# Moving the merged-branch transpose for three of four output quarters from TensorE to VectorE 32×32 blocks plus Pool DMAs

A Trainium2 kernel in raw Bass, reviewed for correctness before it was run.

## The reference

~~~python
import math
import jax, jax.numpy as jnp
from jax import lax
import numpy as np
D_MODEL = 2048
BATCH = 1
SEQ = 256
DEPTH = 1
SB_HEADS = 4
SB_HEAD_DIM = 256
SB_WIDTH = SB_HEADS * SB_HEAD_DIM
Q_BLOCK = 128
K_BLOCK = 128
GM_GROUPS = 4
GM_CHUNK = 128
GM_WIDTH = 512
GM_GROUP_DIM = GM_WIDTH // GM_GROUPS
S5_WIDTH = 512
S5_GROUP_DIM = 16
S5_GROUPS = S5_WIDTH // S5_GROUP_DIM
S5_STATE = 64
S5_DT_MIN = 1e-3
S5_DT_MAX = 1e-1
N_BRANCH = 3
MEM_LEN = 256
X_HEADS = 4
X_HEAD_DIM = 128
X_WIDTH = X_HEADS * X_HEAD_DIM
FFN_HIDDEN = ((8 * D_MODEL + 3 * 256 - 1) // (3 * 256)) * 256
RMS_EPS = 1e-6
OFF_Q = SB_WIDTH
OFF_K = OFF_Q + SB_WIDTH
OFF_V = OFF_K + SB_WIDTH
OFF_GM = OFF_V + 2 * GM_WIDTH
OFF_S5 = OFF_GM + S5_WIDTH
N_IN = OFF_S5 + N_BRANCH * D_MODEL
kernel_name = "hybrid_sb_gmlp_s5_gated_block"
def rms_norm(x, gain):
    xf = x.astype(jnp.float32)
    y = xf * lax.rsqrt(jnp.mean(xf * xf, axis=-1, keepdims=True) + RMS_EPS)
    return (y * gain.astype(jnp.float32)).astype(x.dtype)
def stick_breaking_attention(q, k, v):
    b, h, s, dh = q.shape
    nb = s // Q_BLOCK
    scale = dh ** -0.5
    kb_idx = jnp.arange(K_BLOCK)
    u_strict = (kb_idx[:, None] > kb_idx[None, :]).astype(jnp.float32)
    outs = []
    for i in range(nb):
        klen = (i + 1) * Q_BLOCK
        nkb = klen // K_BLOCK
        qi = q[:, :, i * Q_BLOCK:(i + 1) * Q_BLOCK]
        ki = k[:, :, :klen]
        vi = v[:, :, :klen]
        z = jnp.einsum('bhqd,bhkd->bhqk', qi, ki, preferred_element_type=jnp.float32) * scale
        qpos = i * Q_BLOCK + jnp.arange(Q_BLOCK)
        mask = jnp.arange(klen)[None, :] < qpos[:, None]
        ls_neg = jax.nn.log_sigmoid(-z)
        log_1m = jnp.where(mask, ls_neg, 0.0).reshape(b, h, Q_BLOCK, nkb, K_BLOCK)
        local = jnp.einsum('bhqcj,js->bhqcs', log_1m, u_strict)
        blk = jnp.sum(log_1m, axis=-1)
        c_idx = jnp.arange(nkb)
        m_strict = (c_idx[:, None] > c_idx[None, :]).astype(jnp.float32)
        carry = jnp.einsum('bhqc,cd->bhqd', blk, m_strict)
        log_w = (z + ls_neg).reshape(b, h, Q_BLOCK, nkb, K_BLOCK) + local + carry[..., None]
        w = jnp.where(mask, jnp.exp(log_w.reshape(b, h, Q_BLOCK, klen)), 0.0)
        o = jnp.einsum('bhqk,bhkd->bhqd', w.astype(v.dtype), vi, preferred_element_type=jnp.float32)
        outs.append(o.astype(v.dtype))
    return jnp.concatenate(outs, axis=2)
def spatial_gating(uv, v_gain, w_s, b_s):
    u, v = jnp.split(uv, 2, axis=-1)
    v = rms_norm(v, v_gain)
    b, s, _ = v.shape
    vc = v.reshape(b, s // GM_CHUNK, GM_CHUNK, GM_GROUPS, GM_GROUP_DIM)
    causal = jnp.tril(jnp.ones((GM_CHUNK, GM_CHUNK), dtype=bool))
    w = jnp.where(causal[None], w_s, 0.0).astype(v.dtype)
    mixed = jnp.einsum('gts,bcsgd->bctgd', w, vc) + b_s.T.astype(v.dtype)[None, None, :, :, None]
    return u * mixed.reshape(b, s, GM_WIDTH)
def _ssm_combine(left, right):
    a1r, a1i, b1r, b1i = left
    a2r, a2i, b2r, b2i = right
    return (a2r * a1r - a2i * a1i,
            a2r * a1i + a2i * a1r,
            a2r * b1r - a2i * b1i + b2r,
            a2r * b1i + a2i * b1r + b2i)
def s5_layer(u, lam_re, lam_im, log_dt, b_re, b_im, c_re, c_im, d_skip, w_glu):
    bsz, s, _ = u.shape
    f32 = jnp.float32
    ug = u.reshape(bsz, s, S5_GROUPS, S5_GROUP_DIM).astype(f32)
    lr, li = lam_re.astype(f32), lam_im.astype(f32)
    dt = jnp.exp(log_dt.astype(f32))[:, None]
    mag = jnp.exp(lr * dt)
    a_re, a_im = mag * jnp.cos(li * dt), mag * jnp.sin(li * dt)
    den = lr * lr + li * li
    x_ = a_re - 1.0
    f_re = (x_ * lr + a_im * li) / den
    f_im = (a_im * lr - x_ * li) / den
    br, bi = b_re.astype(f32), b_im.astype(f32)
    bb_re = f_re[..., None] * br - f_im[..., None] * bi
    bb_im = f_re[..., None] * bi + f_im[..., None] * br
    bu_re = jnp.einsum('bsgc,gnc->bsgn', ug, bb_re)
    bu_im = jnp.einsum('bsgc,gnc->bsgn', ug, bb_im)
    shp = (1, s, S5_GROUPS, S5_STATE)
    ar = jnp.broadcast_to(a_re[None, None], shp)
    ai = jnp.broadcast_to(a_im[None, None], shp)
    _, _, x_re, x_im = lax.associative_scan(_ssm_combine, (ar, ai, bu_re, bu_im), axis=1)
    y = (jnp.einsum('bsgn,gcn->bsgc', x_re, c_re.astype(f32))
         - jnp.einsum('bsgn,gcn->bsgc', x_im, c_im.astype(f32))
         + d_skip.astype(f32).reshape(S5_GROUPS, S5_GROUP_DIM) * ug)
    y = jax.nn.gelu(y.reshape(bsz, s, S5_WIDTH)).astype(u.dtype)
    a, g = jnp.split(y @ w_glu, 2, axis=-1)
    return a * jax.nn.sigmoid(g)
def memory_cross_attention(h, mem_n, w_q, w_kv, w_o):
    b, s, _ = h.shape
    q = (h @ w_q).reshape(b, s, X_HEADS, X_HEAD_DIM)
    k, v = jnp.split(mem_n @ w_kv, 2, axis=-1)
    k = k.reshape(b, MEM_LEN, X_HEADS, X_HEAD_DIM)
    v = v.reshape(b, MEM_LEN, X_HEADS, X_HEAD_DIM)
    z = jnp.einsum('bshd,bmhd->bhsm', q, k, preferred_element_type=jnp.float32) * (X_HEAD_DIM ** -0.5)
    p = jax.nn.softmax(z, axis=-1).astype(v.dtype)
    o = jnp.einsum('bhsm,bmhd->bshd', p, v)
    return o.reshape(b, s, X_WIDTH) @ w_o
def setup_inputs(seed: int = 0) -> dict:
    key = jax.random.key(seed)
    ks = jax.random.split(key, 32)
    L, D = DEPTH, D_MODEL
    def nrm(k, shape, fan_in):
        return jax.random.normal(k, shape, jnp.float32) * (fan_in ** -0.5)
    def gain(k, shape):
        return 1.0 + 0.02 * jax.random.normal(k, shape, jnp.float32)
    n_idx = jnp.arange(S5_STATE, dtype=jnp.float32)
    return {
        "x": jax.random.normal(ks[0], (BATCH, SEQ, D), jnp.float32),
        "mem": jax.random.normal(ks[1], (BATCH, MEM_LEN, D), jnp.float32),
        "mix_pre_gain": gain(ks[2], (L, D)),
        "mix_post_gain": gain(ks[3], (L, D)),
        "w_in": nrm(ks[4], (L, D, N_IN), D),
        "gm_v_gain": gain(ks[5], (L, GM_WIDTH)),
        "gm_w_s": nrm(ks[6], (L, GM_GROUPS, GM_CHUNK, GM_CHUNK), GM_CHUNK),
        "gm_b_s": gain(ks[7], (L, GM_GROUPS, GM_CHUNK)),
        "s5_lam_re": -0.5 + 0.01 * jax.random.normal(ks[8], (L, S5_GROUPS, S5_STATE), jnp.float32),
        "s5_lam_im": jnp.pi * n_idx + 0.01 * jax.random.normal(ks[9], (L, S5_GROUPS, S5_STATE), jnp.float32),
        "s5_log_dt": jax.random.uniform(ks[10], (L, S5_GROUPS), jnp.float32,
                                        minval=math.log(S5_DT_MIN), maxval=math.log(S5_DT_MAX)),
        "s5_b_re": nrm(ks[11], (L, S5_GROUPS, S5_STATE, S5_GROUP_DIM), 2 * S5_GROUP_DIM),
        "s5_b_im": nrm(ks[12], (L, S5_GROUPS, S5_STATE, S5_GROUP_DIM), 2 * S5_GROUP_DIM),
        "s5_c_re": nrm(ks[13], (L, S5_GROUPS, S5_GROUP_DIM, S5_STATE), 2 * S5_STATE),
        "s5_c_im": nrm(ks[14], (L, S5_GROUPS, S5_GROUP_DIM, S5_STATE), 2 * S5_STATE),
        "s5_d": jax.random.normal(ks[15], (L, S5_WIDTH), jnp.float32),
        "s5_w_glu": nrm(ks[16], (L, S5_WIDTH, 2 * S5_WIDTH), S5_WIDTH),
        "w_br_a": nrm(ks[17], (L, SB_WIDTH, D), SB_WIDTH),
        "w_br_b": nrm(ks[18], (L, GM_WIDTH, D), GM_WIDTH),
        "w_br_c": nrm(ks[19], (L, S5_WIDTH, D), S5_WIDTH),
        "w_out": nrm(ks[20], (L, D, D), D),
        "xattn_pre_gain": gain(ks[21], (L, D)),
        "xattn_post_gain": gain(ks[22], (L, D)),
        "mem_gain": gain(ks[23], (L, D)),
        "w_xq": nrm(ks[24], (L, D, X_WIDTH), D),
        "w_xkv": nrm(ks[25], (L, D, 2 * X_WIDTH), D),
        "w_xo": nrm(ks[26], (L, X_WIDTH, D), X_WIDTH),
        "ffn_pre_gain": gain(ks[27], (L, D)),
        "ffn_post_gain": gain(ks[28], (L, D)),
        "w_ffn_in": nrm(ks[29], (L, D, 2 * FFN_HIDDEN), D),
        "w_ffn_out": nrm(ks[30], (L, FFN_HIDDEN, D), FFN_HIDDEN),
    }
def reference(x, mem, mix_pre_gain, mix_post_gain, w_in, gm_v_gain, gm_w_s, gm_b_s,
              s5_lam_re, s5_lam_im, s5_log_dt, s5_b_re, s5_b_im, s5_c_re, s5_c_im, s5_d,
              s5_w_glu, w_br_a, w_br_b, w_br_c, w_out, xattn_pre_gain, xattn_post_gain,
              mem_gain, w_xq, w_xkv, w_xo, ffn_pre_gain, ffn_post_gain, w_ffn_in, w_ffn_out):
    b, s, d = x.shape
    for l in range(DEPTH):
        h = rms_norm(x, mix_pre_gain[l])
        proj = h @ w_in[l]
        q, k, v, gm_uv, s5_u, gates = jnp.split(proj, [OFF_Q, OFF_K, OFF_V, OFF_GM, OFF_S5], axis=-1)
        to_heads = lambda t: t.reshape(b, s, SB_HEADS, SB_HEAD_DIM).transpose(0, 2, 1, 3)
        y_a = stick_breaking_attention(to_heads(q), to_heads(k), to_heads(v))
        y_a = y_a.transpose(0, 2, 1, 3).reshape(b, s, SB_WIDTH) @ w_br_a[l]
        y_b = spatial_gating(jax.nn.gelu(gm_uv), gm_v_gain[l], gm_w_s[l], gm_b_s[l]) @ w_br_b[l]
        y_c = s5_layer(s5_u, s5_lam_re[l], s5_lam_im[l], s5_log_dt[l], s5_b_re[l], s5_b_im[l],
                       s5_c_re[l], s5_c_im[l], s5_d[l], s5_w_glu[l]) @ w_br_c[l]
        g = jax.nn.sigmoid(gates).reshape(b, s, N_BRANCH, d)
        merged = g[:, :, 0] * y_a + g[:, :, 1] * y_b + g[:, :, 2] * y_c
        x = x + rms_norm(merged @ w_out[l], mix_post_gain[l])
        h = rms_norm(x, xattn_pre_gain[l])
        m = rms_norm(mem, mem_gain[l])
        x = x + rms_norm(memory_cross_attention(h, m, w_xq[l], w_xkv[l], w_xo[l]), xattn_post_gain[l])
        h = rms_norm(x, ffn_pre_gain[l])
        gt, up = jnp.split(h @ w_ffn_in[l], 2, axis=-1)
        x = x + rms_norm((jax.nn.silu(gt) * up) @ w_ffn_out[l], ffn_post_gain[l])
    return x
_drawn_inputs = setup_inputs
def setup_inputs(seed=0):
    import zlib
    import numpy as np
    out = dict(_drawn_inputs(seed))
    spreads = {}
    factors = {'mix_pre_gain': 2.837,
     'mix_post_gain': 3.756,
     'gm_v_gain': 8.0,
     'gm_b_s': 6.261,
     's5_lam_re': 64.0,
     's5_lam_im': 33.648,
     's5_log_dt': 34.648,
     's5_b_re': 46.504,
     's5_b_im': 46.784,
     's5_c_re': 46.2,
     's5_c_im': 47.792,
     'xattn_pre_gain': 4.467,
     'xattn_post_gain': 13.451,
     'mem_gain': 3.202,
     'ffn_pre_gain': 11.316,
     'ffn_post_gain': 21.761}
    for name, (base, spread) in spreads.items():
        noise = np.random.default_rng([zlib.crc32(name.encode()), seed]).standard_normal(out[name].shape)
        drawn = base * np.exp(spread * noise) if base else spread * noise
        out[name] = __import__('jax').numpy.asarray(drawn.astype(out[name].dtype))
    for name, factor in factors.items():
        out[name] = (out[name] * factor).astype(out[name].dtype)
    return out
~~~

## The kernel before

This version passed the check below.

Parts that the change does not touch are left out, as marked.

~~~python
from contextlib import ExitStack
import math
import concourse.bass as bass
from concourse import mybir
F32 = mybir.dt.float32
F32R = mybir.dt.float32r
BF16 = mybir.dt.bfloat16
ACT = mybir.ActivationFunctionType
ALU = mybir.AluOpType
AX = mybir.AxisListType
P = 128
HALVES = 2
SEQ = P * HALVES
D = 2048
NC = 512
KT = D // P
UK = 2
RING = 4
CU = KT // UK
HEADS, HDIM = 4, 256
GROUPS, GCHUNK = 4, 128
S5_PAIRS, S5_TILES = 16, 4
STATE, GCH = 64, 16
XHEADS, XDIM = 4, 128
FFN = 5632
OFF_GATES = 3072 + 1024 + 512
OFF_S5 = 3072 + 1024
EPS = 1e-6
U_S5, U_PRE, U_PROJ, U_MID, U_GLU, U_GATE = 0, 8, 32, 96, 104, 108
U_BR, U_OUT, U_MK, U_XQ, U_MV = 172, 204, 236, 244, 252
U_XO, U_FI, U_FO, U_END = 260, 268, 444, 532
G_S5, G_PRE, G_PROJ, G_MID, G_GLU, G_GATE, G_BR, G_OUT, G_MK, G_XQ, G_MV, G_XO, G_FI, G_FO = (
    0, 1, 4, 12, 13, 15, 23, 35, 39, 40, 41, 42, 46, 68)
T_GLU, T_BR, T_X1, T_X2 = 0, 2, 10, 18
N_X, N_GM, N_Y1, N_MEM, N_X1, N_Y2, N_X2, N_Y3 = range(8)
C_MIX, C_XAT, C_MEM, C_FFN, C_LRE, C_LIM, C_LDT, C_D, C_BS, C_END = 0, 16, 32, 48, 64, 80, 96, 112, 116, 120
TWO_PI = 2 * math.pi
PI_A = 6.28125
PI_B = 0.0019350051879882812
PI_C = TWO_PI - PI_A - PI_B
ROUND = 1.5 * 2 ** 23
PI_MAX = 3.1415925
class Chain:
    def __init__(self, engine, sem):
        self.engine, self.sem, self.count, self.offset = engine, sem, 0, 0
    def enter(self, reg, first, per):
# ... lines 47 to 51 left out
    def link(self, instruction):
        instruction.then_inc(self.sem, 1)
        self.count += 1
        self.engine.wait_ge(self.sem, self.offset + self.count)
def trunk(nc, units, x, x_t, mem, mem_t, columns, gm_ws_t, s5_b_t, s5_c_t, gm_v_gain,
          mix_post_gain, xattn_post_gain, ffn_post_gain, out):
    with ExitStack() as ctx:
        base = (nc.sbuf_base + 31) // 32 * 32
        KB = 1024
        def at(name, kb, shape, dt=F32):
            return nc.alloc_sbuf_tensor_at(name, [P] + shape, dt, offset=base + int(kb * KB))
        def ps(name, shape):
            return ctx.enter_context(nc.psum_tensor(name, shape, F32))
        def sem(name):
            return ctx.enter_context(nc.semaphore(name))
# ... lines 67 to 114 left out
        kT = at("kT", 188, [2, SEQ])
        z_sb = at("z_sb", 190, [384])
        ez = at("ez", 191.5, [384])
        lz = at("lz", 193, [384])
        sp = at("sp", 194.5, [384])
        zm = at("zm", 196, [384])
        wz = at("wz", 197.5, [384])
        ws_st = at("ws_st", 199, [P])
        wsT = at("wsT", 199.5, [P])
        yb = at("yb", 200, [HALVES, P])
        xres = at("xres", 180, [HALVES, D])
        mg = at("mg", 196, [HALVES, NC])
        mt = at("mt", 200, [NC])
        mT_hi = at("mT_hi", 80, [KT, SEQ], F32R)
        mT_lo = at("mT_lo", 96, [KT, SEQ], F32R)
        mq = at("mq", 140, [HALVES, D])
        m_raw = at("m_raw", 156, [KT, SEQ])
        yg = at("yg", 116, [HALVES, D])
        post_gain = at("post_gain", 132, [D])
        k_tok = at("k_tok", 140, [HALVES, XHEADS, XDIM])
        v_tok = at("v_tok", 144, [HALVES, XHEADS, XDIM])
        q_tok = at("q_tok", 148, [HALVES, XHEADS, XDIM])
        kxT = at("kxT", 152, [XHEADS, SEQ])
        qxT = at("qxT", 156, [XHEADS, SEQ])
        prob = at("prob", 160, [XHEADS, HALVES, SEQ])
# ... lines 140 to 191 left out
        qkv_staged, qk_turned, qT_ready, kT_ready, z_done, z_ready, l_ready = (
            sem("qkv_staged"), sem("qk_turned"), sem("qT_ready"), sem("kT_ready"), sem("z_done"),
            sem("z_ready"), sem("l_ready"))
        sp_ready, tail_done, lw_ready, w_exp, wz_ready, ya_done, ya_hi, ya_lo = (
            sem("sp_ready"), sem("tail_done"), sem("lw_ready"), sem("w_exp"), sem("wz_ready"),
            sem("ya_done"), sem("ya_hi"), sem("ya_lo"))
        ws_landed, wsT_ready, mixed_done, yb_ready, yb_turned, yb_hi, yb_lo = (
            sem("ws_landed"), sem("wsT_ready"), sem("mixed_done"), sem("yb_ready"),
            sem("yb_turned"), sem("yb_hi"), sem("yb_lo"))
        mg_ready, xres_landed, gain_landed, mq_landed, m_raw_landed, mq_squared = (
            sem("mg_ready"), sem("xres_landed"), sem("gain_landed"), sem("mq_landed"), sem("m_raw_landed"),
            sem("mq_squared"))
        h_blocked = sem("h_blocked")
        hT_turned, hT_hi_ready, hT_ready = sem("hT_turned"), sem("hT_hi_ready"), sem("hT_ready")
        squared, x1_ready, x2_ready = sem("squared"), sem("x1_ready"), sem("x2_ready")
        k_turned, kx_ready, q_turned, qx_ready = sem("k_turned"), sem("kx_ready"), sem("q_turned"), sem("qx_ready")
        xz_done, xmax_ready, xexp_done, xp_ready, p_turned, pT_ready, xo_done, xo_hi, xo_lo = (
            sem("xz_done"), sem("xmax_ready"), sem("xexp_done"), sem("xp_ready"), sem("p_turned"),
            sem("pT_ready"), sem("xo_done"), sem("xo_hi"), sem("xo_lo"))
        y3_scaled, out_ready, out1_ready, out_landed = (
            sem("y3_scaled"), sem("out_ready"), sem("out1_ready"), sem("out_landed"))
        block = ctx.enter_context(nc.Block())
        x_v = x[0].rearrange("(h p) d -> p h d", p=P)
        mem_v = mem[0].rearrange("(h p) d -> p h d", p=P)
        out_v = out[0].rearrange("(h p) d -> p h d", p=P)
        @block.sync
        def _(sp_):
            def load(u, slot):
                if not isinstance(u, int) or u >= RING:
                    sp_.wait_ge(lo_ready, u - (RING - 1))
                src = units[u] if isinstance(u, int) else units[bass.ds(u, 1)].rearrange("o p n -> (o p) n")
                sp_.dma_start(raw[:, slot].rearrange("p a b -> p (a b)"), src).then_inc(w_landed[slot], 16)
            def load_x_turned(j):
                ks = slice(UK * j, UK * (j + 1))
                sp_.dma_start(x_raw[:, ks], x_t[:, ks]).then_inc(xT_landed[j], 16)
            def load_x(n):
                sp_.dma_start(x_tok[:, :, n * NC:(n + 1) * NC], x_v[:, :, n * NC:(n + 1) * NC]).then_inc(x_landed[n], 16)
# ... lines 229 to 252 left out
        def _(pool):
# ... lines 254 to 268 left out
            g.memset(sinT[:, :, 0:1], 0.0).then_inc(table_seeded, 1)
            pool.wait_ge(x_landed[3], 16)
            g.dma_start(B_all[:], s5_b_t).then_inc(b_landed, 16)
            g.dma_start(C_all[:], s5_c_t).then_inc(c_landed, 16)
# ... lines 273 to 275 left out
            for h in range(HALVES):
                pool.wait_ge(acc_taken[h], G_S5 + 1)
            pool.wait_ge(b_landed, 16)
            stage_s5(0)
            with pool.Fori(1, S5_TILES) as i:
                pool.wait_ge(s5_turned, i)
                pool.wait_ge(s5_bu, i)
                stage_s5(i)
            def stage_head(i):
# ... lines 285 to 289 left out
            for h in range(HALVES):
                pool.wait_ge(acc_taken[h], G_MID)
            pool.wait_ge(gT_ready, 4)
            stage_head(0)
            load_ws(0)
            with pool.Fori(1, HEADS) as i:
                pool.wait_ge(ya_done, i)
                stage_head(i)
                pool.wait_ge(wsT_ready, i)
                load_ws(i)
            pool.wait_ge(yb_lo, 4)
            pool.wait_ge(ya_lo, 4)
            g.dma_start(xres[:], x_v).then_inc(xres_landed, 16)
            pool.wait_ge(mg_ready, 4)
            g.dma_start(m_raw[:], mem_t).then_inc(m_raw_landed, 16)
            g.dma_start(mq[:], mem_v).then_inc(mq_landed, 16)
            g.dma_start(post_gain[:], mix_post_gain[0:1].to_broadcast([P, D])).then_inc(gain_landed, 16)
            for h in range(HALVES):
                pool.wait_ge(acc_taken[h], G_OUT + 4)
            g.dma_start(post_gain[:], xattn_post_gain[0:1].to_broadcast([P, D])).then_inc(gain_landed, 16)
            def spread_blocks(i):
                pool.wait_ge(h_blocked, i)
                if i > 1:
                    pool.wait_ge(hT_ready, i - 1)
                for a in range(4):
                    for b in range(4):
                        g.dma_start(hT_st[32 * a:32 * a + 32, :, b].rearrange("p h k c -> p h (k c)"),
                                    h_blk[32 * b:32 * b + 32, :, a].rearrange("p h k c -> p h (k c)")).then_inc(hT_turned, 16)
            spread_blocks(1)
            for i in range(2, 12):
                spread_blocks(i)
            pool.wait_ge(unit_used, U_FO)
            g.dma_start(post_gain3[:], ffn_post_gain[0:1].to_broadcast([P, D])).then_inc(gain_landed, 16)
            for n in range(1, 4):
                pool.wait_ge(y3_scaled, n)
                q = slice(n * NC, (n + 1) * NC)
                g.tensor_tensor(xres[:, 1, q], xres[:, 1, q], yg3[:, 1, q], ALU.add).then_inc(out1_ready, 1)
        @block.scalar
        def _(act):
            own = Chain(act, act_own)
# ... lines 330 to 332 left out
            def split(ub, qb, j):
# ... lines 334 to 337 left out
                if not isinstance(u, int) or u >= RING:
                    act.wait_ge(unit_used, u - (RING - 1))
                a_.activation(w_hi[:, j % RING], raw[:, j % RING], ACT.Copy).then_inc(hi_ready, 1)
            def wait_acc(h, g, u_last):
                if h == 0:
                    act.wait_ge(acc0_full, g + 1)
                else:
                    act.wait_ge(unit_used, u_last + 1)
            def take(g, u_last, dst, func, norm=None, b=0):
                for h in range(HALVES):
                    wait_acc(h, g, u_last)
                    src = bank(b, h)
                    d = dst(h)
                    if len(d.shape) == 3:
                        src = src.rearrange("p (b c) -> p b c", c=P)
                    a_.activation(d, src, func, scale=r_of(norm, h) if norm is not None else 1.0).then_inc(acc_taken[h], 1)
            def square(g, u_last, n, col, before, b=0):
                for h in range(HALVES):
                    wait_acc(h, g, u_last)
                    a_.activation(junk[:], bank(b, h), ACT.Square,
                                  accum_out=ss[:, n % 4, h, bass.ds(col, 1)]).then_inc(squared, 1)
                    act.wait_ge(squared, before + (h + 1))
            def square_quarter(n, quarter, before):
                for h in range(HALVES):
                    a_.activation(junk[:], xres[:, h, quarter * NC:(quarter + 1) * NC], ACT.Square,
                                  accum_out=ss[:, n % 4, h, quarter:quarter + 1]).then_inc(squared, 1)
                    act.wait_ge(squared, before + h + 1)
            def turn_hi_parts(t, dst, k0, gain=None):
                for b in range(2):
                    act.wait_ge(turned, t + b + 1)
                    if gain is None:
                        last = a_.activation(dst[:, bass.ds(k0 + 2 * b, 2)].rearrange("p k t -> p (k t)"), tr[:, b], ACT.Copy)
                    else:
                        for k in range(2):
                            last = a_.activation(dst[:, bass.ds(k0 + (2 * b + k), 1)].rearrange("p k t -> p (k t)"),
                                                 tr[:, b, k * SEQ:(k + 1) * SEQ], ACT.Copy,
                                                 scale=cols[:, bass.ds(k0 + (gain + 2 * b + k), 1)])
                    last.then_inc(turn_hi, 1)
            def hidden_hi(i):
                act.wait_ge(hT_turned, i * 256)
                ks = bass.ds(i * 4 - 4, 4)
                a_.activation(hT_hi[:, ks].rearrange("p k (g c) -> p k g c", c=32),
                              hT_st[:].rearrange("p h b k c -> p k (h b) c"), ACT.Copy).then_inc(hT_hi_ready, 1)
            def root(n, k):
                act.wait_ge(inv_ready, k + 1)
                a_.activation(rstd[:, n], inv[:, n], ACT.Sqrt).then_inc(rstd_ready, 1)
            def preload(k, func):
                a_.activation(scrap[:, k:k + 1], halfpi[:], func)
            def hi_columns(dst, src, k, gain, ready):
                for kt in range(k, k + UK):
                    last = a_.activation(dst[:, kt], src[:, kt], ACT.Copy, scale=cols[:, gain + kt:gain + kt + 1])
                last.then_inc(ready, 1)
            def x_hi(j):
                act.wait_ge(xT_landed[j], 16)
                hi_columns(xT_hi, x_raw, UK * j, C_MIX, xT_hi_ready)
# ... lines 393 to 397 left out
            act.wait_ge(x0_landed, 16)
            a_.activation(xT_hi[:, 0], x_raw[:, 0], ACT.Copy, scale=cols[:, C_MIX:C_MIX + 1]).then_inc(first_hi, 1)
            act.wait_ge(w0_landed, 16)
            a_.activation(w_hi[:, 0, 0], raw[:, 0, 0], ACT.Copy).then_inc(first_hi, 1)
            act.wait_ge(xT_landed[0], 16)
            a_.activation(xT_hi[:, 1], x_raw[:, 1], ACT.Copy, scale=cols[:, C_MIX + 1:C_MIX + 2]).then_inc(xT_hi_ready, 1)
            act.wait_ge(w_landed[0], 16)
            a_.activation(w_hi[:, 0, 1], raw[:, 0, 1], ACT.Copy).then_inc(hi_ready, 1)
            for j in range(1, RING):
                x_hi(j)
# ... lines 408 to 441 left out
            with act.Fori(0, 4) as i:
                ub, qb = i * 16 + U_PROJ, i * 4 + U_PROJ // RING
                for j in range(16):
                    if j == 0:
                        act.wait_ge(s5_turned, i + 1)
                        a_.activation(uT[:], side[:, 0, 0:SEQ], ACT.Copy).then_inc(s5_uT, 1)
                    if j % CU == CU - 1:
                        c = j // CU
                        take(i * 2 + (G_PROJ + c), ub + j,
                             lambda h: proj[:, bass.ds(i * 8 + 4 * c, 4), h, :], ACT.Copy, N_X)
                    if j == 15:
                        act.wait_ge(s5_ysb, i + 1)
                        a_.activation(g_sb[:], y_sb[:], ACT.Gelu_apprx_tanh).then_inc(s5_gelu, 1)
                        act.wait_ge(s5_gelu, i + 1)
                        a_.activation(gT_hi[:, bass.ds(i, 1)].rearrange("p k t -> p (k t)"), g_sb[:], ACT.Copy).then_inc(gT_hi_ready, 1)
                    split(ub, qb, j + RING)
            def gelu_step(j):
# ... lines 459 to 477 left out
            with act.Fori(0, 4) as i:
                own.enter(i, 0, 2)
                def head_step(j):
                    if j == 1:
                        act.wait_ge(qk_turned, i + 1)
                        a_.activation(qT[:].rearrange("p a b -> p (a b)"), side[:, 0], ACT.Copy).then_inc(qT_ready, 1)
                    if j == 4:
                        act.wait_ge(z_done, i + 1)
                        a_.activation(z_sb[:], side[:, 2, 0:384], ACT.Copy, scale=HDIM ** -0.5).then_inc(z_ready, 1)
                        act.wait_ge(z_ready, i + 1)
                        own.link(a_.activation(ez[:], z_sb[:], ACT.Abs))
                        own.link(a_.activation(ez[:], ez[:], ACT.Exp, scale=-1.0))
                        a_.activation(lz[:], ez[:], ACT.Ln, bias=1.0).then_inc(l_ready, 1)
                    if j == 10:
                        act.wait_ge(yb_turned, i + 1)
                        a_.activation(ybT_hi[:, bass.ds(i, 1)].rearrange("p k t -> p (k t)"), side[:, 1, SEQ:], ACT.Copy).then_inc(yb_hi, 1)
                    if j == 9:
                        act.wait_ge(lw_ready, i + 1)
                        a_.activation(wz[:], zm[:], ACT.Exp).then_inc(w_exp, 1)
                    if j == 13:
                        act.wait_ge(ya_done, i + 1)
                        a_.activation(yaT_hi[:, bass.ds(i * 2, 2)].rearrange("p k t -> p (k t)"), side[:, 2], ACT.Copy).then_inc(ya_hi, 1)
                gate_chunks(i * 16 + U_GATE, i * 4 + U_GATE // RING, i * 2 + G_GATE, i * 2, 2, head_step)
                own.leave(4)
            def branches(i, before):
                ub, qb = i * 8 + U_BR, i * 2 + U_BR // RING
                for j in range(8):
                    if j == 1 and before:
                        turn_hi_parts(i * 2 + (T_BR - 2), xT_hi, i * 4 - 4)
                    if j == 2 and not before:
                        turn_hi_parts(T_GLU, ycT_hi, 0)
                    split(ub, qb, j + RING)
            branches(0, False)
            with act.Fori(1, 4) as i:
                branches(i, True)
            preload(1, ACT.Sqrt)
            for n in range(4):
                for j in range(CU):
                    if n == 0 and j == 2:
                        turn_hi_parts(T_BR + 6, xT_hi, 12)
                    if j == 4:
                        act.wait_ge(m_raw_landed, 16)
                        for k in (4 * n, 4 * n + UK):
                            hi_columns(mT_hi, m_raw, k, C_MEM, mT_hi_ready)
                    if j == 5:
                        act.wait_ge(mq_landed, 16)
                        q = slice(n * NC, (n + 1) * NC)
                        own.link(a_.activation(junk[:], mq[:, 0, q], ACT.Square, accum_out=ss[:, N_MEM % 4, 0, n:n + 1]))
                        a_.activation(junk[:], mq[:, 1, q], ACT.Square, accum_out=ss[:, N_MEM % 4, 1, n:n + 1]).then_inc(mq_squared, 1)
                        act.wait_ge(mq_squared, n + 1)
                    if j == 7:
                        square(G_OUT + n, U_OUT + CU * n + j, N_Y1, n, 2 * n + 2, n % 2)
# ... lines 530 to 541 left out
            for j in range(CU):
# ... lines 543 to 546 left out
                if j == 2:
                    act.wait_ge(k_turned, 1)
                    a_.activation(kxT[:, 0:2].rearrange("p a b -> p (a b)"), side[:, 0], ACT.Copy).then_inc(kx_ready, 1)
                if j == 5:
                    root(N_X1, 4)
# ... lines 552 to 562 left out
            for j in range(CU):
                if j == 0:
                    act.wait_ge(q_turned, 1)
                    a_.activation(qxT[:, 0:2].rearrange("p a b -> p (a b)"), side[:, 0], ACT.Copy).then_inc(qx_ready, 1)
                if j == 3:
                    act.wait_ge(xmax_ready, 1)
# ... lines 569 to 573 left out
                if j == 6:
                    for hd in range(2):
                        act.wait_ge(p_turned, hd + 1)
                        a_.activation(pT[:, hd].rearrange("p a b -> p (a b)"), side[:, hd], ACT.Copy).then_inc(pT_ready, 1)
                if j == 7:
                    take(G_MV, U_MV + j, lambda h: v_tok[:, h].rearrange("p a b -> p (a b)"), ACT.Copy, N_MEM)
                    for b in range(2):
                        act.wait_ge(xo_done, b + 1)
                        a_.activation(oT_hi[:, 2 * b:2 * b + 2].rearrange("p a b -> p (a b)"), tr[:, b], ACT.Copy).then_inc(xo_hi, 1)
                split(U_MV, U_MV // RING, j + RING)
            for j in range(8):
# ... lines 585 to 622 left out
            for n in range(1, 4):
                act.wait_ge(acc_taken[1], G_FO + (n + 1))
                q = slice(n * NC, (n + 1) * NC)
                a_.activation(yg3[:, 1, q], yg3[:, 1, q], ACT.Copy, scale=r_of(N_Y3, 1)).then_inc(y3_scaled, 1)
        @block.vector
        def _(dve):
            own = Chain(dve, dve_own)
            v_ = nc.vector
            def split(ub, j):
# ... lines 632 to 635 left out
                dve.wait_ge(hi_ready, u + 1)
                v_.tensor_tensor(w_lo[:, s], raw[:, s], w_hi[:, s].bitcast(F32), ALU.subtract).then_inc(lo_ready, 1)
            def wait_acc(h, g, u_last):
                if h == 0:
                    dve.wait_ge(acc0_full, g + 1)
                else:
                    dve.wait_ge(unit_used, u_last + 1)
            def turn_lo_parts(t, dst_hi, dst_lo, k0, gain=None, k0_gain=None):
                for b in range(2):
                    dve.wait_ge(turn_hi, t + b + 1)
                    if gain is None:
                        ks = bass.ds(k0 + 2 * b, 2)
                        last = v_.tensor_tensor(dst_lo[:, ks].rearrange("p k t -> p (k t)"), tr[:, b],
                                                dst_hi[:, ks].rearrange("p k t -> p (k t)").bitcast(F32), ALU.subtract)
                    else:
                        for k in range(2):
                            ks = bass.ds(k0 + (2 * b + k), 1)
                            last = v_.scalar_tensor_tensor(
                                dst_lo[:, ks].rearrange("p k t -> p (k t)"), tr[:, b, k * SEQ:(k + 1) * SEQ],
                                cols[:, bass.ds(k0 + (gain + 2 * b + k), 1)],
                                dst_hi[:, ks].rearrange("p k t -> p (k t)").bitcast(F32), ALU.mult, ALU.subtract)
                    last.then_inc(turn_lo, 1)
            def hidden_turn(i):
                for h in range(HALVES):
                    dve.wait_ge(acc_taken[h], i * 2 + G_FI)
                for h in range(HALVES):
                    last = v_.transpose(h_blk[:, h].rearrange("p a k c -> p k a c"),
                                        hb[:, h].rearrange("p (k a c) -> p k a c", k=4, a=4))
                last.then_inc(h_blocked, 1)
            def hidden_lo(i):
                dve.wait_ge(hT_hi_ready, i)
                ks = bass.ds(i * 4 - 4, 4)
                v_.tensor_tensor(hT_lo[:, ks].rearrange("p k (g c) -> p k g c", c=32),
                                 hT_st[:].rearrange("p h b k c -> p k (h b) c"),
                                 hT_hi[:, ks].rearrange("p k (g c) -> p k g c", c=32).bitcast(F32),
                                 ALU.subtract).then_inc(hT_ready, 1)
            def inverse(n, width, squares):
                if squares:
                    dve.wait_ge(squared, squares)
                parts = 1 if n == N_GM else 4
                own.link(v_.tensor_reduce(inv[:, n], ss[:, n % 4, :, 0:parts], AX.X, ALU.add))
                own.link(v_.tensor_scalar(inv[:, n], inv[:, n], 1.0 / width, EPS, ALU.mult, ALU.add))
                v_.reciprocal(inv[:, n], inv[:, n]).then_inc(inv_ready, 1)
            def gained(sq, dst, gain, col, b=0, norm=None):
                for h in range(HALVES):
                    dve.wait_ge(squared, sq + h)
                    if norm is not None and h == 1:
                        inverse(norm, D, 0)
                    v_.tensor_tensor(dst[:, h, bass.ds(col, NC)], bank(b, h), gain[:, bass.ds(col, NC)],
                                     ALU.mult).then_inc(acc_taken[h], 1)
            def residual(n, src, norm, ready, g_end):
                for h in range(HALVES):
                    if n == 3:
# ... lines 689 to 692 left out
                last.then_inc(ready, 1)
            def lo_columns(dst_hi, dst_lo, src, k, gain, hi_count, ready):
                dve.wait_ge(hi_count[0], hi_count[1])
                for kt in range(k, k + UK):
# ... lines 697 to 703 left out
            v_.scalar_tensor_tensor(xT_lo[:, 0], x_raw[:, 0], cols[:, C_MIX:C_MIX + 1], xT_hi[:, 0].bitcast(F32),
                                    ALU.mult, ALU.subtract).then_inc(first_lo, 1)
            dve.wait_ge(first_hi, 2)
            v_.tensor_tensor(w_lo[:, 0, 0], raw[:, 0, 0], w_hi[:, 0, 0].bitcast(F32), ALU.subtract).then_inc(first_lo, 1)
            dve.wait_ge(xT_hi_ready, 1)
            v_.scalar_tensor_tensor(xT_lo[:, 1], x_raw[:, 1], cols[:, C_MIX + 1:C_MIX + 2], xT_hi[:, 1].bitcast(F32),
                                    ALU.mult, ALU.subtract).then_inc(xT_lo_ready, 1)
            dve.wait_ge(hi_ready, 1)
            v_.tensor_tensor(w_lo[:, 0, 1], raw[:, 0, 1], w_hi[:, 0, 1].bitcast(F32), ALU.subtract).then_inc(lo_ready, 1)
            for j in range(1, RING):
                dve.wait_ge(xT_landed[j], 16)
# ... lines 715 to 754 left out
            def table_level(k, parts):
                L = 1 << k
# ... lines 757 to 817 left out
            with dve.Fori(0, 4) as i:
# ... lines 819 to 827 left out
                for j in range(16):
# ... lines 829 to 879 left out
                    if j == 15:
# ... lines 881 to 885 left out
                        v_.tensor_tensor(gT_lo[:, k1].rearrange("p k t -> p (k t)"), g_sb[:],
                                         gT_hi[:, k1].rearrange("p k t -> p (k t)").bitcast(F32), ALU.subtract).then_inc(gT_ready, 1)
                    split(ub, j + RING)
                own.leave(4)
# ... lines 890 to 906 left out
            with dve.Fori(0, 4) as i:
                own.enter(i, 0, 2)
                ub = i * 16 + U_GATE
                for j in range(16):
# ... lines 911 to 928 left out
                    if j == 8:
                        dve.wait_ge(tail_done, i + 1)
                        v_.tensor_tensor(zm[:], zm[:], side[:, 3, 0:384], ALU.subtract).then_inc(lw_ready, 1)
                    if j == 12:
                        dve.wait_ge(yb_hi, i + 1)
                        k1 = bass.ds(i, 1)
                        v_.tensor_tensor(ybT_lo[:, k1].rearrange("p k t -> p (k t)"), side[:, 1, SEQ:],
                                         ybT_hi[:, k1].rearrange("p k t -> p (k t)").bitcast(F32), ALU.subtract).then_inc(yb_lo, 1)
                    if j == 10:
                        dve.wait_ge(w_exp, i + 1)
                        v_.tensor_tensor(wz[:, 0:P], wz[:, 0:P], lt[:], ALU.mult)
                        v_.tensor_tensor(wz[:, SEQ:], wz[:, SEQ:], lt[:], ALU.mult).then_inc(wz_ready, 1)
                    if j == 14:
                        dve.wait_ge(ya_hi, i + 1)
                        k2 = bass.ds(i * 2, 2)
                        v_.tensor_tensor(yaT_lo[:, k2].rearrange("p k t -> p (k t)"), side[:, 2],
                                         yaT_hi[:, k2].rearrange("p k t -> p (k t)").bitcast(F32), ALU.subtract).then_inc(ya_lo, 1)
                    split(ub, j + RING)
                own.leave(4)
            def branches(i, before):
                ub = i * 8 + U_BR
                for j in range(8):
                    if j == 1 and before:
                        turn_lo_parts(i * 2 + (T_BR - 2), xT_hi, xT_lo, i * 4 - 4)
                    if j == 2 and not before:
                        turn_lo_parts(T_GLU, ycT_hi, ycT_lo, 0)
                    if j in (3, 5, 7):
                        br = (j - 3) // 2
                        for h in range(HALVES):
                            wait_acc(h, i * 3 + (G_BR + br), ub + j)
                            if br == 0 and h == 0:
                                dve.wait_ge(acc_taken[1], G_BR)
                            gate = gates[:, bass.ds(i + 4 * br, 1), h].rearrange("p o n -> p (o n)")
                            if br == 0:
                                v_.tensor_tensor(mg[:, h], bank(br, h), gate, ALU.mult).then_inc(acc_taken[h], 1)
                            else:
                                v_.tensor_tensor(mt[:], bank(br, h), gate, ALU.mult).then_inc(acc_taken[h], 1)
                                dve.wait_ge(acc_taken[h], i * 3 + (G_BR + br + 1))
                                last = v_.tensor_tensor(mg[:, h], mg[:, h], mt[:], ALU.add)
                                if br == 2 and h == 1:
                                    last.then_inc(mg_ready, 1)
                                    dve.wait_ge(mg_ready, i + 1)
                                else:
                                    own.link(last)
                    split(ub, j + RING)
            branches(0, False)
            with dve.Fori(1, 4) as i:
                own.enter(i, 1, 3)
                branches(i, True)
                own.leave(3)
            for n in range(4):
                for j in range(CU):
                    if n == 0 and j == 2:
                        turn_lo_parts(T_BR + 6, xT_hi, xT_lo, 12)
                    if j == 4:
                        dve.wait_ge(m_raw_landed, 16)
                        for b in range(2):
                            lo_columns(mT_hi, mT_lo, m_raw, 4 * n + UK * b, C_MEM, (mT_hi_ready, 2 * n + b + 1), mT_lo_ready)
                    if j == 7:
                        dve.wait_ge(gain_landed, 16)
                        gained(2 * n + 3, yg, post_gain, n * NC, n % 2, N_Y1 if n == 3 else None)
                    split(U_OUT, CU * n + j + RING)
            for j in range(CU):
                if j == 0:
                    dve.wait_ge(rstd_ready, 3)
                    dve.wait_ge(xres_landed, 16)
# ... lines 995 to 1011 left out
            MX, NB, SUM, INV = range(4)
            for j in range(CU):
# ... lines 1014 to 1031 left out
                if j == 7:
                    for b in range(2):
                        dve.wait_ge(xo_hi, b + 1)
                        v_.tensor_tensor(oT_lo[:, 2 * b:2 * b + 2].rearrange("p a b -> p (a b)"), tr[:, b],
                                         oT_hi[:, 2 * b:2 * b + 2].rearrange("p a b -> p (a b)").bitcast(F32), ALU.subtract).then_inc(xo_lo, 1)
                split(U_MV, j + RING)
            for j in range(8):
# ... lines 1039 to 1096 left out
        def _(pe):
# ... lines 1098 to 1203 left out
                            tt = pe.transpose(side[:, 1, SEQ + h * P:SEQ + (h + 1) * P], yb[:, h], ident[:])
                        tt.then_inc(yb_turned, 1)
                    if j == 12:
                        pe.wait_ge(wz_ready, i + 1)
                        for dc in range(2):
                            pe.matmul(side[:, 2, dc * SEQ:(dc + 1) * SEQ], v_st[:, dc, 0], wz[:, 0:SEQ], start=True, stop=False)
                            mm = pe.matmul(side[:, 2, dc * SEQ + P:(dc + 1) * SEQ], v_st[:, dc, 1], wz[:, SEQ:], start=False, stop=True)
                        mm.then_inc(ya_done, 1)
                for c in range(2):
                    chunk(i * 16 + U_GATE, CU * c, i * 2 + (G_GATE + c), CU, xT_hi, xT_lo, head_step, b=3 * c, lag=2)
            def branches(i, before):
                def step(j):
                    if j == 1 and before:
                        pe.wait_ge(mg_ready, i)
                        turn(i * 2 + (T_BR - 2), mg[:])
                    if j == 2 and not before:
                        for h in range(HALVES):
                            pe.wait_ge(acc_taken[h], G_BR)
                        turn(T_GLU, yc[:])
                ub = i * 8 + U_BR
                chunk(ub, 0, i * 3 + G_BR, 4, yaT_hi, yaT_lo, step, lag=3 if before else 2)
                chunk(ub, 4, i * 3 + (G_BR + 1), 2, ybT_hi, ybT_lo, b=1, lag=3)
                if not before:
                    pe.wait_ge(turn_lo, T_GLU + 2)
                chunk(ub, 6, i * 3 + (G_BR + 2), 2, ycT_hi, ycT_lo, b=2, lag=3)
            pe.wait_ge(ya_lo, 4)
            pe.wait_ge(yb_lo, 4)
            branches(0, False)
            with pe.Fori(1, 4) as i:
                branches(i, True)
            for n in range(4):
                def out_step(j):
                    if j == 1:
                        pe.wait_ge(mg_ready, 4)
                        turn(T_BR + 6, mg[:])
                if n == 0:
                    pe.wait_ge(turn_lo, T_BR + 6)
                chunk(U_OUT, CU * n, n + G_OUT, 6, xT_hi, xT_lo, out_step, last=False, b=n % 2, lag=2)
                if n == 0:
                    pe.wait_ge(turn_lo, T_BR + 8)
                chunk(U_OUT, CU * n + 6, n + G_OUT, 2, xT_hi, xT_lo, first=False, k0=6 * UK, b=n % 2)
            def x1_step(j):
                if 4 <= j < 8:
                    pe.wait_ge(x1_ready, j - 3)
                    turn(T_X1 + 2 * (j - 4), xres[:, :, (j - 4) * NC:(j - 3) * NC])
            def heads_turned(src, done):
                for b in range(2):
                    for hd in range(2 * b, 2 * b + 2):
                        for h in range(HALVES):
                            c = (hd % 2) * SEQ + h * P
                            tt = pe.transpose(side[:, b, c:c + P], src[:, h, hd], ident[:])
                    tt.then_inc(done, 1)
            pe.wait_ge(mT_lo_ready, 8)
            chunk(U_MK, 0, G_MK, CU, mT_hi, mT_lo, x1_step, lag=2)
# ... lines 1258 to 1262 left out
            for n in range(4):
                pe.wait_ge(turn_lo, T_X1 + 2 * n + 2)
                chunk(U_XQ, 2 * n, G_XQ, 2, xT_hi, xT_lo, k_step, first=(n == 0), last=(n == 3), k0=4 * n, b=2, lag=2)
            def soft_step(j):
# ... lines 1267 to 1305 left out
            for n in range(4):
                pe.wait_ge(turn_lo, T_X2 + 2 * n + 2)
                chunk(U_FI, 2 * n, G_FI, 2, xT_hi, xT_lo, first=(n == 0), last=(n == 3), k0=4 * n)
                if n < 2:
# ... lines 1310 to 1323 left out
def kernel(**inputs):
# ... lines 1325 to 1372 left out
    for name, a in laid.items():
        a = _np.ascontiguousarray(a)
        arrays[f"in_{name}"] = a
        args.append(nc.dram_tensor(f"in_{name}", a.shape, _mybir.dt.from_np(a.dtype), kind="ExternalInput").ap())
    args.append(nc.dram_tensor("out_0", (1, SEQ, D), F32, kind="ExternalOutput").ap())
# ... lines 1378 to 1381 left out
~~~

## The change

The merged gate output `mg` must be turned feature-major before the `w_out` matmul. For the first three column quarters, the change replaces the TensorE transposes through PSUM with the path the FFN hidden state already uses. VectorE transposes 32×32 blocks into `m_blk`, sixteen Pool DMAs spread the blocks into `m_st`, and ScalarE and VectorE split the result into `xT_hi` and `xT_lo`. This takes transposes and PSUM evacuations out of the branch loop; the last quarter stays on TensorE, and the `T_*` counters are renumbered.

~~~diff
--- before.py
+++ after.py
@@ -30,9 +30,9 @@
 U_BR, U_OUT, U_MK, U_XQ, U_MV = 172, 204, 236, 244, 252
 U_XO, U_FI, U_FO, U_END = 260, 268, 444, 532
 G_S5, G_PRE, G_PROJ, G_MID, G_GLU, G_GATE, G_BR, G_OUT, G_MK, G_XQ, G_MV, G_XO, G_FI, G_FO = (
     0, 1, 4, 12, 13, 15, 23, 35, 39, 40, 41, 42, 46, 68)
-T_GLU, T_BR, T_X1, T_X2 = 0, 2, 10, 18
+T_GLU, T_BR, T_X1, T_X2 = 0, 2, 4, 12
 N_X, N_GM, N_Y1, N_MEM, N_X1, N_Y2, N_X2, N_Y3 = range(8)
 C_MIX, C_XAT, C_MEM, C_FFN, C_LRE, C_LIM, C_LDT, C_D, C_BS, C_END = 0, 16, 32, 48, 64, 80, 96, 112, 116, 120
 TWO_PI = 2 * math.pi
 PI_A = 6.28125
@@ -123,8 +123,10 @@
         wsT = at("wsT", 199.5, [P])
         yb = at("yb", 200, [HALVES, P])
         xres = at("xres", 180, [HALVES, D])
         mg = at("mg", 196, [HALVES, NC])
+        m_blk = at("m_blk", 112, [HALVES, 4, 4, 32])
+        m_st = at("m_st", 116, [HALVES, 4, 4, 32])
         mt = at("mt", 200, [NC])
         mT_hi = at("mT_hi", 80, [KT, SEQ], F32R)
         mT_lo = at("mT_lo", 96, [KT, SEQ], F32R)
         mq = at("mq", 140, [HALVES, D])
@@ -200,8 +202,9 @@
             sem("yb_turned"), sem("yb_hi"), sem("yb_lo"))
         mg_ready, xres_landed, gain_landed, mq_landed, m_raw_landed, mq_squared = (
             sem("mg_ready"), sem("xres_landed"), sem("gain_landed"), sem("mq_landed"), sem("m_raw_landed"),
             sem("mq_squared"))
+        m_blocked, m_turned, m_hi, m_lo = sem("m_blocked"), sem("m_turned"), sem("m_hi"), sem("m_lo")
         h_blocked = sem("h_blocked")
         hT_turned, hT_hi_ready, hT_ready = sem("hT_turned"), sem("hT_hi_ready"), sem("hT_ready")
         squared, x1_ready, x2_ready = sem("squared"), sem("x1_ready"), sem("x2_ready")
         k_turned, kx_ready, q_turned, qx_ready = sem("k_turned"), sem("kx_ready"), sem("q_turned"), sem("qx_ready")
@@ -299,8 +302,18 @@
                 load_ws(i)
             pool.wait_ge(yb_lo, 4)
             pool.wait_ge(ya_lo, 4)
             g.dma_start(xres[:], x_v).then_inc(xres_landed, 16)
+            def spread(dst, src, done):
+                for a in range(4):
+                    for b in range(4):
+                        g.dma_start(dst[32 * a:32 * a + 32, :, b].rearrange("p h k c -> p h (k c)"),
+                                    src[32 * b:32 * b + 32, :, a].rearrange("p h k c -> p h (k c)")).then_inc(done, 16)
+            for i in range(1, 4):
+                pool.wait_ge(m_blocked, i)
+                if i > 1:
+                    pool.wait_ge(m_lo, i - 1)
+                spread(m_st, m_blk, m_turned)
             pool.wait_ge(mg_ready, 4)
             g.dma_start(m_raw[:], mem_t).then_inc(m_raw_landed, 16)
             g.dma_start(mq[:], mem_v).then_inc(mq_landed, 16)
             g.dma_start(post_gain[:], mix_post_gain[0:1].to_broadcast([P, D])).then_inc(gain_landed, 16)
@@ -310,12 +323,9 @@
             def spread_blocks(i):
                 pool.wait_ge(h_blocked, i)
                 if i > 1:
                     pool.wait_ge(hT_ready, i - 1)
-                for a in range(4):
-                    for b in range(4):
-                        g.dma_start(hT_st[32 * a:32 * a + 32, :, b].rearrange("p h k c -> p h (k c)"),
-                                    h_blk[32 * b:32 * b + 32, :, a].rearrange("p h k c -> p h (k c)")).then_inc(hT_turned, 16)
+                spread(hT_st, h_blk, hT_turned)
             spread_blocks(1)
             for i in range(2, 12):
                 spread_blocks(i)
             pool.wait_ge(unit_used, U_FO)
@@ -372,13 +382,14 @@
                             last = a_.activation(dst[:, bass.ds(k0 + (2 * b + k), 1)].rearrange("p k t -> p (k t)"),
                                                  tr[:, b, k * SEQ:(k + 1) * SEQ], ACT.Copy,
                                                  scale=cols[:, bass.ds(k0 + (gain + 2 * b + k), 1)])
                     last.then_inc(turn_hi, 1)
+            def blocks_hi(dst, src, k0, landed, count, done):
+                act.wait_ge(landed, count)
+                a_.activation(dst[:, bass.ds(k0, 4)].rearrange("p k (g c) -> p k g c", c=32),
+                              src[:].rearrange("p h b k c -> p k (h b) c"), ACT.Copy).then_inc(done, 1)
             def hidden_hi(i):
-                act.wait_ge(hT_turned, i * 256)
-                ks = bass.ds(i * 4 - 4, 4)
-                a_.activation(hT_hi[:, ks].rearrange("p k (g c) -> p k g c", c=32),
-                              hT_st[:].rearrange("p h b k c -> p k (h b) c"), ACT.Copy).then_inc(hT_hi_ready, 1)
+                blocks_hi(hT_hi, hT_st, i * 4 - 4, hT_turned, i * 256, hT_hi_ready)
             def root(n, k):
                 act.wait_ge(inv_ready, k + 1)
                 a_.activation(rstd[:, n], inv[:, n], ACT.Sqrt).then_inc(rstd_ready, 1)
             def preload(k, func):
@@ -501,10 +512,10 @@
                 own.leave(4)
             def branches(i, before):
                 ub, qb = i * 8 + U_BR, i * 2 + U_BR // RING
                 for j in range(8):
-                    if j == 1 and before:
-                        turn_hi_parts(i * 2 + (T_BR - 2), xT_hi, i * 4 - 4)
+                    if j == 6 and before:
+                        blocks_hi(xT_hi, m_st, i * 4 - 4, m_turned, i * 256, m_hi)
                     if j == 2 and not before:
                         turn_hi_parts(T_GLU, ycT_hi, 0)
                     split(ub, qb, j + RING)
             branches(0, False)
@@ -513,9 +524,9 @@
             preload(1, ACT.Sqrt)
             for n in range(4):
                 for j in range(CU):
                     if n == 0 and j == 2:
-                        turn_hi_parts(T_BR + 6, xT_hi, 12)
+                        turn_hi_parts(T_BR, xT_hi, 12)
                     if j == 4:
                         act.wait_ge(m_raw_landed, 16)
                         for k in (4 * n, 4 * n + UK):
                             hi_columns(mT_hi, m_raw, k, C_MEM, mT_hi_ready)
@@ -654,22 +665,26 @@
                                 dst_lo[:, ks].rearrange("p k t -> p (k t)"), tr[:, b, k * SEQ:(k + 1) * SEQ],
                                 cols[:, bass.ds(k0 + (gain + 2 * b + k), 1)],
                                 dst_hi[:, ks].rearrange("p k t -> p (k t)").bitcast(F32), ALU.mult, ALU.subtract)
                     last.then_inc(turn_lo, 1)
+            def to_blocks(dst, src, done):
+                for h in range(HALVES):
+                    last = v_.transpose(dst[:, h].rearrange("p a k c -> p k a c"),
+                                        src[:, h].rearrange("p (k a c) -> p k a c", k=4, a=4))
+                last.then_inc(done, 1)
+            def blocks_lo(dst_hi, dst, src, k0, hi_done, count, done):
+                dve.wait_ge(hi_done, count)
+                ks = bass.ds(k0, 4)
+                v_.tensor_tensor(dst[:, ks].rearrange("p k (g c) -> p k g c", c=32),
+                                 src[:].rearrange("p h b k c -> p k (h b) c"),
+                                 dst_hi[:, ks].rearrange("p k (g c) -> p k g c", c=32).bitcast(F32),
+                                 ALU.subtract).then_inc(done, 1)
             def hidden_turn(i):
                 for h in range(HALVES):
                     dve.wait_ge(acc_taken[h], i * 2 + G_FI)
-                for h in range(HALVES):
-                    last = v_.transpose(h_blk[:, h].rearrange("p a k c -> p k a c"),
-                                        hb[:, h].rearrange("p (k a c) -> p k a c", k=4, a=4))
-                last.then_inc(h_blocked, 1)
+                to_blocks(h_blk, hb, h_blocked)
             def hidden_lo(i):
-                dve.wait_ge(hT_hi_ready, i)
-                ks = bass.ds(i * 4 - 4, 4)
-                v_.tensor_tensor(hT_lo[:, ks].rearrange("p k (g c) -> p k g c", c=32),
-                                 hT_st[:].rearrange("p h b k c -> p k (h b) c"),
-                                 hT_hi[:, ks].rearrange("p k (g c) -> p k g c", c=32).bitcast(F32),
-                                 ALU.subtract).then_inc(hT_ready, 1)
+                blocks_lo(hT_hi, hT_lo, hT_st, i * 4 - 4, hT_hi_ready, i, hT_ready)
             def inverse(n, width, squares):
                 if squares:
                     dve.wait_ge(squared, squares)
                 parts = 1 if n == N_GM else 4
@@ -947,10 +962,12 @@
                 own.leave(4)
             def branches(i, before):
                 ub = i * 8 + U_BR
                 for j in range(8):
-                    if j == 1 and before:
-                        turn_lo_parts(i * 2 + (T_BR - 2), xT_hi, xT_lo, i * 4 - 4)
+                    if j == 0 and before:
+                        to_blocks(m_blk, mg, m_blocked)
+                    if j == 7 and before:
+                        blocks_lo(xT_hi, xT_lo, m_st, i * 4 - 4, m_hi, i, m_lo)
                     if j == 2 and not before:
                         turn_lo_parts(T_GLU, ycT_hi, ycT_lo, 0)
                     if j in (3, 5, 7):
                         br = (j - 3) // 2
@@ -978,9 +995,9 @@
                 own.leave(3)
             for n in range(4):
                 for j in range(CU):
                     if n == 0 and j == 2:
-                        turn_lo_parts(T_BR + 6, xT_hi, xT_lo, 12)
+                        turn_lo_parts(T_BR, xT_hi, xT_lo, 12)
                     if j == 4:
                         dve.wait_ge(m_raw_landed, 16)
                         for b in range(2):
                             lo_columns(mT_hi, mT_lo, m_raw, 4 * n + UK * b, C_MEM, (mT_hi_ready, 2 * n + b + 1), mT_lo_ready)
@@ -1212,11 +1229,8 @@
                 for c in range(2):
                     chunk(i * 16 + U_GATE, CU * c, i * 2 + (G_GATE + c), CU, xT_hi, xT_lo, head_step, b=3 * c, lag=2)
             def branches(i, before):
                 def step(j):
-                    if j == 1 and before:
-                        pe.wait_ge(mg_ready, i)
-                        turn(i * 2 + (T_BR - 2), mg[:])
                     if j == 2 and not before:
                         for h in range(HALVES):
                             pe.wait_ge(acc_taken[h], G_BR)
                         turn(T_GLU, yc[:])
@@ -1234,14 +1248,14 @@
             for n in range(4):
                 def out_step(j):
                     if j == 1:
                         pe.wait_ge(mg_ready, 4)
-                        turn(T_BR + 6, mg[:])
+                        turn(T_BR, mg[:])
                 if n == 0:
-                    pe.wait_ge(turn_lo, T_BR + 6)
+                    pe.wait_ge(m_lo, 3)
                 chunk(U_OUT, CU * n, n + G_OUT, 6, xT_hi, xT_lo, out_step, last=False, b=n % 2, lag=2)
                 if n == 0:
-                    pe.wait_ge(turn_lo, T_BR + 8)
+                    pe.wait_ge(turn_lo, T_BR + 2)
                 chunk(U_OUT, CU * n + 6, n + G_OUT, 2, xT_hi, xT_lo, first=False, k0=6 * UK, b=n % 2)
             def x1_step(j):
                 if 4 <= j < 8:
                     pe.wait_ge(x1_ready, j - 3)
~~~

## The check

The check is the build for the chip, then a run in the instruction-level simulator with its race detector on. The run must end, and the outputs must be finite and agree with the reference within bounds. The ways it can end:

A. it passes
B. a data race: two accesses to the same memory (SBUF, PSUM or DRAM) that nothing orders, a PSUM bank conflict among them
C. a semaphore race: a wait that different increments can meet, or an increment or clear that is not ordered with a wait and can change what the wait sees
D. deadlock or hang: instructions wait on each other for ever, whether the build finds the cycle, the simulator stops, or the run times out
E. NaN or inf turns up in an output or on the way
F. wrong values: finite, but they differ from the reference by more than the check allows
G. a read of memory that was never written or still holds another tile's data, or an access out of bounds
H. the build refuses the kernel: no space, an operand or instruction that the hardware rules do not allow, or a check of the builder such as low-precision accumulation
I. the chip stops the program with an error

## The review, before the run

**Same-engine reuse of `mg` (least trusted).** `to_blocks(m_blk, mg, m_blocked)` reads `mg` on VectorE at j=0 of trips 1–3. At j=3 the same engine overwrites it with `v_.tensor_tensor(mg[:, h], bank(br, h), gate, ALU.mult)`.
- No semaphore closes this pair. The j=3 wait is on TensorE's group over units ub..ub+3, and their `w_lo` splits were issued before the transpose. The splits at j=0..2 wait on `hi_ready`, which does not depend on the transpose either.
- The first load that depends on a split after the transpose is unit ub+8, which VectorE consumes at j=4, one step too late.
- Only VectorE's in-order queue protects this write-after-read, with three splits in between. The Trainium skill's VectorE page reports stale same-engine read-after-write, which is a different hazard.
- The kernel does self-wait for repeated writes to `junk`, so a strict detector could object here.

**Read of `mg`.** Earlier adds are covered by `own.link(last)` and by `dve.wait_ge(mg_ready, i + 1)`, so the transpose sees finished data.

**`m_blk`.** VectorE writes it and sixteen DMAs read it after `pool.wait_ge(m_blocked, i)`. `m_blocked` sits on the second transpose only, as in the old `hidden_turn`. The next write is at j=0 of trip i+1. By then VectorE has waited `m_hi` = i at j=7, and ScalarE raised that only after `m_turned` reached 256·i. Safe.

**`m_st`.** ScalarE reads it after 256·i, and VectorE reads it after `m_hi`. The Pool refills it only after `m_lo` = i−1. Safe.

**Counts.** Each spread is 16 DMAs × 16 = 256, giving 256, 512 and 768. No later spread starts before the earlier full count is consumed, so no partial count can satisfy a wait. `m_blocked`, `m_hi` and `m_lo` each reach 3.

**Placement.** `m_blk` is 4 KB at 112–116 and `m_st` 4 KB at 116–120. `mT_lo` ends at 112. `yg` starts at 116 and is first written at j=7 of the first output chunk. That write follows `m_lo` 3 → TensorE → `squared` → VectorE. `gates` would fit exactly in 132–180, which matches the loads there waiting for `mg_ready` 4. The `yaT`, `ybT` and `ycT` buffers would fit in 80–112. These allocations are not shown, so some risk remains.

**Layout.** `m_blk[32b+c', h, a, k, r]` = `mg[32b+r, h, 128k+32a+c']`. The spread puts that in `m_st[32a+c', h, b, k, r]`. Reading it as `p k (h b) c` gives feature 128k+p and token 128h+32b+c, which is correct. Trips 1–3 fill k 0–11, exactly what the first six output units use.

**`xT_hi`/`xT_lo` overwrite.** The gate matmuls finish before branch group 0, which precedes `mg_ready` and the whole chain. `pe.wait_ge(m_lo, 3)` covers the ScalarE write transitively through `m_hi`.

**Turn counters.** GLU takes 0–2, the one remaining branch turn 2–4, X1 4–12 and X2 12–20. `T_BR + 2` = 4 is correct for k 12–15. Every visible use is symbolic.

**Deadlock.** ScalarE at j=6 needs only the VectorE j=0 transpose and the DMAs. VectorE at j=7 needs ScalarE at j=6. The splits ScalarE passes first need `unit_used` up to ub+6, which needs only earlier VectorE splits and bank releases. The Pool has finished head staging by then, and it waits for `mg_ready` 4 after the three spreads. No cycle.

**Build and numerics.** The access patterns, fp32 transposes and DMA shapes follow the FFN path, which already passed. Values are moved unchanged, with the same hi/lo split.

Chances: A 0.55, B 0.32, C 0.02, D 0.03, E 0.01, F 0.04, G 0.01, H 0.015, I 0.005.

Forecast: A

## The result

The version failed with a data race.

~~~text
RaceCondition: Single-core race (core 0)
WRITE(mg_108) without proper synchronization with prior op READ(mg_108) which is DVE instruction #534, but this WRITE is only synchronized with DVE instructions through #533.
Prior Instruction I-2897 : DVE StreamTranspose out=[dt.float32@m_blk_109_set:[[1024, 128], [32, 4], [128, 4], [1, 32]]] in=[dt.float32@mg_108_set:[[1024, 128], [1, 512]]] 
Current Instruction I-2919 : DVE TensorTensor out=[dt.float32@mg_108_set:[[1024, 128], [1, 512]]] in=[dt.float32@acc_set:[[1024, 128], [1, 512]], dt.float32@gates_67_set:R[DVE_tmp_2924][[12288, 128], [1, 512]]] op=AluOpType.mult  update:S[acc0_taken]++1
~~~

## The repair

A later version passed the same check. Against the failing version:

~~~diff
--- before.py
+++ after.py
@@ -965,18 +965,20 @@
                 for j in range(8):
                     if j == 0 and before:
                         to_blocks(m_blk, mg, m_blocked)
                     if j == 7 and before:
                         blocks_lo(xT_hi, xT_lo, m_st, i * 4 - 4, m_hi, i, m_lo)
                     if j == 2 and not before:
                         turn_lo_parts(T_GLU, ycT_hi, ycT_lo, 0)
                     if j in (3, 5, 7):
                         br = (j - 3) // 2
+                        if j == 3 and before:
+                            dve.wait_ge(m_blocked, i)
                         for h in range(HALVES):
                             wait_acc(h, i * 3 + (G_BR + br), ub + j)
                             if br == 0 and h == 0:
                                 dve.wait_ge(acc_taken[1], G_BR)
                             gate = gates[:, bass.ds(i + 4 * br, 1), h].rearrange("p o n -> p (o n)")
                             if br == 0:
                                 v_.tensor_tensor(mg[:, h], bank(br, h), gate, ALU.mult).then_inc(acc_taken[h], 1)
                             else:
                                 v_.tensor_tensor(mt[:], bank(br, h), gate, ALU.mult).then_inc(acc_taken[h], 1)
~~~

## Why

**The two accesses.** Both are on VectorE, in one call of `branches(i, True)`.
- At j=0 the new `to_blocks(m_blk, mg, m_blocked)` issues two transposes, one per half of `mg`. Only the second carries `m_blocked`, through `last.then_inc(done, 1)`.
- At j=3 the unchanged `v_.tensor_tensor(mg[:, h], bank(br, h), gate, ALU.mult)` overwrites the same halves.

The reported write has `update:S[acc0_taken]++1`, so by that name it is the h=0 multiply. The prior read is printed with no update, which fits the h=0 transpose.

**Why the waits reach only #533.** Between j=0 and the h=0 write at j=3, VectorE waits for these things:
- The visible wait of the splits at j=0..2, `dve.wait_ge(hi_ready, u + 1)`, for units ub+4..ub+6. ScalarE raises `hi_ready` for a unit after its load and after `unit_used`. The load of unit u waits for `lo_ready` ≥ u−3. Unit ub+6 therefore needs only the splits up to ub+2.
- `wait_acc(0, …)`, for TensorE's group over units ub..ub+3. The newest split that group needs is unit ub+3. It was issued at j=7 of the previous call, by `split(ub, j + RING)`.
- `acc_taken[1]` ≥ G_BR, which was met long before.

The split of ub+3 is the last VectorE work shown before the transposes. It therefore fits #533, with the h=0 transpose as #534. The first load that needs a split issued after the transposes is unit ub+8, since `lo_ready` ≥ ub+5 means the split of ub+4 is done. VectorE first depends on that load at j=4, after the write.

**What the change removed.** Before it, TensorE read `mg`. VectorE's `turn_lo_parts(i * 2 + (T_BR - 2), xT_hi, xT_lo, i * 4 - 4)` at j=1 waited on `turn_hi`. ScalarE raised that only after waiting on `turned`. So that call also ordered the reads of `mg` before the rewrite at j=3. The j=3 `wait_acc` on TensorE's group would have ordered them too, if `chunk`, whose body is left out, runs `step(1)` ahead of that group's last h=0 matmul; with the reader on VectorE it no longer does. Its replacement, `blocks_lo`, waits at j=7, after the rewrite.

**The repair.** `dve.wait_ge(m_blocked, i)` at j=3 stands before the `for h` loop, so it covers the writes to both halves. The h=1 write has the same gap, because, by the visible code, `unit_used` ≥ ub+4 needs no later split either; the message names the h=0 write alone.

`m_blocked` rises once per trip of `dve.Fori(1, 4)`, so i is the exact count. `and before` leaves out `branches(0, False)`, where no transpose has run. The increment comes from VectorE's own earlier instruction, so the wait cannot block for ever.

This is real ordering on completion of the reads, and the repaired version passed. The waits on `m_turned`, `m_hi` and `m_lo`, the placement of `m_blk` and `m_st`, and the renumbered `T_*` values are unchanged by the repair, and the message names none of them.

**Not settled.** The trip of the reported pair cannot be counted, because parts of VectorE's stream are left out. That #533 is the split of ub+3 rests on the visible order.

## On a chip

Probably only the checker objects: between the h=0 read and its overwrite VectorE issues the second transpose and three splits, and the Trainium skill's PSUM page calls VectorE's queue strict FIFO. The skill's VectorE page measures a same-engine read-after-write as stale and names one intervening operation as enough to remove it, but it measures no write-after-read. Harmlessness is therefore an inference that no run above tests.

## The review in hindsight

The review found the exact pair, and its arithmetic matches the tool message: the j=3 wait covers splits issued before the transposes, and unit ub+8 comes "one step too late". It then forecast A, with B at 0.32.

Two of its statements hold: "Only VectorE's in-order queue protects this write-after-read, with three splits in between", and the skill's stale read is "a different hazard". What went wrong is the weight put on them: the forecast took it as likelier than not that queue order would count as synchronisation for a write-after-read.

The passing kernel argued against this. It makes an engine wait for its own earlier work even where no value is passed on. ScalarE waits for its own completion, through `squared`, `mq_squared` or `own.link`, after each shown write of the throwaway `junk`, a practice the review itself cited. VectorE follows its adds into `mg` with `own.link(last)` or `dve.wait_ge(mg_ready, i + 1)`, which also orders the read of `mt` before its next write.

One more check would have sharpened the case. The deleted `turn_lo_parts` call at j=1 had been a wait that ordered the old reads of `mg` before the j=3 overwrite, and its replacement waits only at j=7. Having found no semaphore that closes the pair, the review's own evidence pointed to B.

## What to carry to other kernels

When a read moves from one engine to the engine that later overwrites the buffer, look for the waits that used to order the two; one may sit in a line the change deletes or moves later, and one that stays may no longer cover the read. This race detector does not take issue order on one VectorE queue as ordering for a write-after-read, so trace each overwrite to a wait on a semaphore raised by the reading instruction or, on the same compute queue, by a later engine instruction, or to an explicit drain between the two on that queue; for a DMA that reads, wait for its own full count, and the increment of a trailing nop is by itself no completion signal. Find the newest instruction of the engine's own stream that its waits reach; if the read is newer, wait before the write on the read's own increment or on that of a later compute instruction of the same engine, as `m_blocked` does here for the h=0 read, or put an explicit drain between the two.
